# SSD chunk loop: fused clamp-and-mask of the decay matrix, and output transposes deferred by one chunk

A Trainium2 kernel in Tile, reviewed for correctness before it was run.

## The reference

~~~python
import math
import jax, jax.numpy as jnp
from jax import lax
import numpy as np
D_MODEL = 1024
BATCH = 1
SEQ = 1024
DEPTH = 1
N_META = 16
LEAD = 128
PAD = LEAD - N_META
EPS = 1e-6
GLA_HEADS = 4
GLA_DK = D_MODEL // 2
GLA_DV = D_MODEL
GLA_HK = GLA_DK // GLA_HEADS
GLA_HV = GLA_DV // GLA_HEADS
GLA_RANK = 16
GLA_NORMALIZER = 16.0
GLA_CHUNK = 64
SWA_HQ = 16
SWA_HKV = 2
SWA_HD = 64
SWA_GRP = SWA_HQ // SWA_HKV
SWA_WINDOW = 128
SWA_BLOCK = 128
SSD_DINNER = 2 * D_MODEL
SSD_HEADDIM = 64
SSD_HEADS = SSD_DINNER // SSD_HEADDIM
SSD_GROUPS = 4
SSD_HPG = SSD_HEADS // SSD_GROUPS
SSD_DSTATE = 128
SSD_CONV = 4
SSD_CHUNK = 128
SSD_XBC = SSD_DINNER + 2 * SSD_GROUPS * SSD_DSTATE
N_BRANCH = 3
D_FF = 4 * D_MODEL
IN_SIZES = (GLA_DK, GLA_DK, GLA_DV, GLA_DV, GLA_RANK,
            SWA_HQ * SWA_HD, SWA_HKV * SWA_HD, SWA_HKV * SWA_HD,
            SSD_DINNER, SSD_XBC, SSD_HEADS,
            N_BRANCH * D_MODEL)
N_IN = sum(IN_SIZES)
kernel_name = "hybrid_gla_swa_ssd_gated_merge"
def _rmsnorm(x, g):
    xf = x.astype(jnp.float32)
    y = xf * lax.rsqrt(jnp.mean(xf * xf, axis=-1, keepdims=True) + EPS)
    return (y * g.astype(jnp.float32)).astype(x.dtype)
def _gla(q, k, v, r, g_lr, w_gate_up, b_gate_up, norm_w):
    f32 = jnp.float32
    bsz, L, _ = q.shape
    n = L // GLA_CHUNK
    gk = jax.nn.log_sigmoid((g_lr @ w_gate_up).astype(f32) + b_gate_up.astype(f32)) / GLA_NORMALIZER
    def chunk(t, hd):
        return t.astype(f32).reshape(bsz, n, GLA_CHUNK, GLA_HEADS, hd)
    qc = chunk(q, GLA_HK) * (GLA_HK ** -0.5)
    kc = chunk(k, GLA_HK)
    vc = chunk(v, GLA_HV)
    G = jnp.cumsum(chunk(gk, GLA_HK), axis=2)
    G_last = G[:, :, -1]
    q_dec = qc * jnp.exp(G)
    k_inv = kc * jnp.exp(-G)
    causal = jnp.tril(jnp.ones((GLA_CHUNK, GLA_CHUNK), dtype=bool))
    attn = jnp.where(causal, jnp.einsum('bnihd,bnjhd->bnhij', q_dec, k_inv), 0.0)
    o_intra = jnp.einsum('bnhij,bnjhv->bnihv', attn, vc)
    k_end = kc * jnp.exp(G_last[:, :, None] - G)
    chunk_kv = jnp.einsum('bnjhd,bnjhv->bnhdv', k_end, vc)
    decay = jnp.exp(G_last)
    def step(S, inp):
        dec, kv = inp
        return S * dec[..., None] + kv, S
    S0 = jnp.zeros((bsz, GLA_HEADS, GLA_HK, GLA_HV), f32)
    _, S_prev = lax.scan(step, S0, (jnp.moveaxis(decay, 1, 0), jnp.moveaxis(chunk_kv, 1, 0)))
    S_prev = jnp.moveaxis(S_prev, 0, 1)
    o_inter = jnp.einsum('bnihd,bnhdv->bnihv', q_dec, S_prev)
    o = (o_intra + o_inter).reshape(bsz, L, GLA_HEADS, GLA_HV)
    o = o * lax.rsqrt(jnp.mean(o * o, axis=-1, keepdims=True) + EPS) * norm_w.astype(f32)
    o = o * jax.nn.silu(r.astype(f32).reshape(bsz, L, GLA_HEADS, GLA_HV))
    return o.reshape(bsz, L, GLA_DV)
def _swa(q, k, v, sinks):
    f32 = jnp.float32
    bsz, L, _ = q.shape
    nb = L // SWA_BLOCK
    qb = q.reshape(bsz, nb, SWA_BLOCK, SWA_HKV, SWA_GRP, SWA_HD)
    kb = k.reshape(bsz, nb, SWA_BLOCK, SWA_HKV, SWA_HD)
    vb = v.reshape(bsz, nb, SWA_BLOCK, SWA_HKV, SWA_HD)
    def with_prev(t):
        prev = jnp.concatenate([jnp.zeros_like(t[:, :1]), t[:, :-1]], axis=1)
        return jnp.concatenate([prev, t], axis=2)
    kw, vw = with_prev(kb), with_prev(vb)
    s = jnp.einsum('bnqhgd,bnkhd->bnhgqk', qb, kw).astype(f32) * (SWA_HD ** -0.5)
    blk = jnp.arange(nb)[:, None] * SWA_BLOCK
    qpos = blk + jnp.arange(SWA_BLOCK)[None]
    kpos = blk - SWA_BLOCK + jnp.arange(2 * SWA_BLOCK)[None]
    dq = qpos[:, :, None] - kpos[:, None, :]
    allowed = (dq >= 0) & (dq < SWA_WINDOW) & (kpos[:, None, :] >= PAD)
    s = jnp.where(allowed[None, :, None, None], s, -jnp.inf)
    sink = jnp.broadcast_to(sinks.astype(f32).reshape(SWA_HKV, SWA_GRP)[None, None, :, :, None, None],
                            s.shape[:-1] + (1,))
    p = jax.nn.softmax(jnp.concatenate([s, sink], axis=-1), axis=-1)[..., :-1]
    o = jnp.einsum('bnhgqk,bnkhd->bnqhgd', p, vw)
    return o.reshape(bsz, L, SWA_HQ * SWA_HD)
def _ssd(z, xbc, dt_raw, conv_w, conv_b, dt_bias, A_log, D_skip, norm_w, valid):
    f32 = jnp.float32
    bsz, L, _ = z.shape
    n = L // SSD_CHUNK
    xbc = lax.conv_general_dilated(xbc, conv_w[:, None, :], window_strides=(1,),
                                   padding=[(SSD_CONV - 1, 0)],
                                   dimension_numbers=('NWC', 'WIO', 'NWC'),
                                   feature_group_count=SSD_XBC) + conv_b
    xbc = jax.nn.silu(xbc.astype(f32))
    xs = xbc[..., :SSD_DINNER]
    Bm = xbc[..., SSD_DINNER:SSD_DINNER + SSD_GROUPS * SSD_DSTATE]
    Cm = xbc[..., SSD_DINNER + SSD_GROUPS * SSD_DSTATE:]
    dt = jax.nn.softplus(dt_raw.astype(f32) + dt_bias.astype(f32)) * valid[None, :, None].astype(f32)
    A = -jnp.exp(A_log.astype(f32)).reshape(SSD_GROUPS, SSD_HPG)
    xc = xs.reshape(bsz, n, SSD_CHUNK, SSD_GROUPS, SSD_HPG, SSD_HEADDIM)
    Bc = Bm.reshape(bsz, n, SSD_CHUNK, SSD_GROUPS, SSD_DSTATE)
    Cc = Cm.reshape(bsz, n, SSD_CHUNK, SSD_GROUPS, SSD_DSTATE)
    dtc = dt.reshape(bsz, n, SSD_CHUNK, SSD_GROUPS, SSD_HPG)
    a_cs = jnp.cumsum(dtc * A, axis=2)
    xdt = xc * dtc[..., None]
    causal = jnp.tril(jnp.ones((SSD_CHUNK, SSD_CHUNK), dtype=bool))
    seg = a_cs[:, :, :, None] - a_cs[:, :, None, :]
    Lmat = jnp.exp(jnp.where(causal[:, :, None, None], seg, -jnp.inf))
    CB = jnp.einsum('bnlgd,bnsgd->bnlsg', Cc, Bc)
    y_diag = jnp.einsum('bnlsgh,bnsghp->bnlghp', CB[..., None] * Lmat, xdt)
    decay_end = jnp.exp(a_cs[:, :, -1:] - a_cs)
    states = jnp.einsum('bnsgd,bnsghp->bnghpd', Bc, xdt * decay_end[..., None])
    chunk_decay = jnp.exp(a_cs[:, :, -1])
    def step(S, inp):
        dec, st = inp
        return S * dec[..., None, None] + st, S
    S0 = jnp.zeros((bsz, SSD_GROUPS, SSD_HPG, SSD_HEADDIM, SSD_DSTATE), f32)
    _, S_prev = lax.scan(step, S0, (jnp.moveaxis(chunk_decay, 1, 0), jnp.moveaxis(states, 1, 0)))
    S_prev = jnp.moveaxis(S_prev, 0, 1)
    y_off = jnp.einsum('bnlgd,bnghpd->bnlghp', Cc, S_prev) * jnp.exp(a_cs)[..., None]
    y = y_diag + y_off + D_skip.astype(f32).reshape(SSD_GROUPS, SSD_HPG)[:, :, None] * xc
    y = y.reshape(bsz, L, SSD_DINNER) * jax.nn.silu(z.astype(f32))
    y = y.reshape(bsz, L, SSD_GROUPS, SSD_DINNER // SSD_GROUPS)
    y = y * lax.rsqrt(jnp.mean(y * y, axis=-1, keepdims=True) + EPS)
    return y.reshape(bsz, L, SSD_DINNER) * norm_w.astype(f32)
def _layer(x, valid, norm_mix, w_in, b_gate, gla_w_gate_up, gla_b_gate_up, gla_norm, swa_sinks,
           ssd_conv_w, ssd_conv_b, ssd_dt_bias, ssd_A_log, ssd_D, ssd_norm,
           w_branch_gla, w_branch_swa, w_branch_ssd, w_out, norm_mlp, w_mlp_in, w_mlp_out):
    bsz, L, _ = x.shape
    vmask = valid[None, :, None]
    h = _rmsnorm(x, norm_mix)
    proj = h @ w_in
    split_pts = [int(v) for v in np.cumsum(IN_SIZES)[:-1]]
    (g_q, g_k, g_v, g_r, g_lr, s_q, s_k, s_v, m_z, m_xbc, m_dt, gate_logits) = jnp.split(proj, split_pts, axis=-1)
    y_a = _gla(g_q, g_k, g_v, g_r, g_lr, gla_w_gate_up, gla_b_gate_up, gla_norm) @ w_branch_gla
    y_b = _swa(s_q, s_k, s_v, swa_sinks) @ w_branch_swa
    y_c = _ssd(m_z, m_xbc, m_dt, ssd_conv_w, ssd_conv_b, ssd_dt_bias, ssd_A_log, ssd_D, ssd_norm, valid) @ w_branch_ssd
    gates = jax.nn.sigmoid(gate_logits.astype(jnp.float32) + b_gate.astype(jnp.float32))
    gates = gates.reshape(bsz, L, N_BRANCH, D_MODEL)
    merged = gates[:, :, 0] * y_a + gates[:, :, 1] * y_b + gates[:, :, 2] * y_c
    x = x + (merged.astype(x.dtype) @ w_out) * vmask
    h2 = _rmsnorm(x, norm_mlp)
    x = x + (jnp.square(jax.nn.relu(h2 @ w_mlp_in)) @ w_mlp_out) * vmask
    return x
def setup_inputs(seed: int = 0) -> dict:
    key = jax.random.key(seed)
    ks = iter(jax.random.split(key, 32))
    def nrm(shape, scale):
        return jax.random.normal(next(ks), shape, jnp.float32) * scale
    x = nrm((BATCH, SEQ, D_MODEL), 1.0)
    meta_tokens = nrm((N_META, D_MODEL), 1.0)
    norm_mix = 1.0 + nrm((DEPTH, D_MODEL), 0.02)
    w_in = nrm((DEPTH, D_MODEL, N_IN), D_MODEL ** -0.5)
    b_gate = nrm((DEPTH, N_BRANCH * D_MODEL), 0.1)
    gla_w_gate_up = nrm((DEPTH, GLA_RANK, GLA_DK), GLA_RANK ** -0.5)
    gla_b_gate_up = nrm((DEPTH, GLA_DK), 0.1)
    gla_norm = 1.0 + nrm((DEPTH, GLA_HV), 0.02)
    swa_sinks = nrm((DEPTH, SWA_HQ), 0.5)
    ssd_conv_w = nrm((DEPTH, SSD_CONV, SSD_XBC), SSD_CONV ** -0.5)
    ssd_conv_b = nrm((DEPTH, SSD_XBC), 0.02)
    dt0 = jnp.exp(jax.random.uniform(next(ks), (DEPTH, SSD_HEADS), jnp.float32,
                                     minval=math.log(1e-3), maxval=math.log(1e-1)))
    ssd_dt_bias = dt0 + jnp.log(-jnp.expm1(-dt0))
    ssd_A_log = jnp.log(jax.random.uniform(next(ks), (DEPTH, SSD_HEADS), jnp.float32, minval=1.0, maxval=16.0))
    ssd_D = 1.0 + nrm((DEPTH, SSD_HEADS), 0.1)
    ssd_norm = 1.0 + nrm((DEPTH, SSD_DINNER), 0.02)
    w_branch_gla = nrm((DEPTH, GLA_DV, D_MODEL), GLA_DV ** -0.5)
    w_branch_swa = nrm((DEPTH, SWA_HQ * SWA_HD, D_MODEL), (SWA_HQ * SWA_HD) ** -0.5)
    w_branch_ssd = nrm((DEPTH, SSD_DINNER, D_MODEL), SSD_DINNER ** -0.5)
    w_out = nrm((DEPTH, D_MODEL, D_MODEL), D_MODEL ** -0.5)
    norm_mlp = 1.0 + nrm((DEPTH, D_MODEL), 0.02)
    w_mlp_in = nrm((DEPTH, D_MODEL, D_FF), D_MODEL ** -0.5)
    w_mlp_out = nrm((DEPTH, D_FF, D_MODEL), D_FF ** -0.5)
    final_norm = 1.0 + nrm((D_MODEL,), 0.02)
    return {"x": x, "meta_tokens": meta_tokens, "norm_mix": norm_mix, "w_in": w_in, "b_gate": b_gate,
            "gla_w_gate_up": gla_w_gate_up, "gla_b_gate_up": gla_b_gate_up, "gla_norm": gla_norm,
            "swa_sinks": swa_sinks, "ssd_conv_w": ssd_conv_w, "ssd_conv_b": ssd_conv_b,
            "ssd_dt_bias": ssd_dt_bias, "ssd_A_log": ssd_A_log, "ssd_D": ssd_D, "ssd_norm": ssd_norm,
            "w_branch_gla": w_branch_gla, "w_branch_swa": w_branch_swa, "w_branch_ssd": w_branch_ssd,
            "w_out": w_out, "norm_mlp": norm_mlp, "w_mlp_in": w_mlp_in, "w_mlp_out": w_mlp_out,
            "final_norm": final_norm}
def reference(x, meta_tokens, norm_mix, w_in, b_gate, gla_w_gate_up, gla_b_gate_up, gla_norm, swa_sinks,
              ssd_conv_w, ssd_conv_b, ssd_dt_bias, ssd_A_log, ssd_D, ssd_norm,
              w_branch_gla, w_branch_swa, w_branch_ssd, w_out, norm_mlp, w_mlp_in, w_mlp_out, final_norm):
    bsz, seq, d = x.shape
    h = jnp.concatenate([jnp.zeros((bsz, PAD, d), x.dtype),
                         jnp.broadcast_to(meta_tokens.astype(x.dtype)[None], (bsz, N_META, d)),
                         x], axis=1)
    valid = (jnp.arange(LEAD + seq) >= PAD).astype(x.dtype)
    for i in range(DEPTH):
        h = _layer(h, valid, norm_mix[i], w_in[i], b_gate[i], gla_w_gate_up[i], gla_b_gate_up[i], gla_norm[i],
                   swa_sinks[i], ssd_conv_w[i], ssd_conv_b[i], ssd_dt_bias[i], ssd_A_log[i], ssd_D[i], ssd_norm[i],
                   w_branch_gla[i], w_branch_swa[i], w_branch_ssd[i], w_out[i], norm_mlp[i], w_mlp_in[i], w_mlp_out[i])
    h = _rmsnorm(h, final_norm)
    return h[:, LEAD:, :]
_first_inputs = setup_inputs
def setup_inputs(seed=0):
    import zlib
    import numpy as np
    out = dict(_first_inputs(seed))
    spreads = {}
    factors = {'norm_mix': 2.796,
     'gla_b_gate_up': 4.169,
     'gla_norm': 21.832,
     'swa_sinks': 64.0,
     'ssd_conv_b': 17.429,
     'ssd_norm': 41.752,
     'norm_mlp': 10.302,
     'final_norm': 7.907,
     'ssd_D': 8.0}
    for name, (base, spread) in spreads.items():
        noise = np.random.default_rng([zlib.crc32(name.encode()), seed]).standard_normal(out[name].shape)
        drawn = base * np.exp(spread * noise) if base else spread * noise
        out[name] = __import__('jax').numpy.asarray(drawn.astype(out[name].dtype))
    for name, factor in factors.items():
        out[name] = (out[name] * factor).astype(out[name].dtype)
    return out
_narrow_inputs = setup_inputs
def setup_inputs(seed=0):
    out = dict(_narrow_inputs(seed))
    wider = {'gla_norm': 3.88, 'swa_sinks': 4.2, 'ssd_D': 4.63, 'ssd_norm': 3.91, 'final_norm': 3.17}
    for name, times in wider.items():
        mean = out[name].mean()
        out[name] = (mean + times * (out[name] - mean)).astype(out[name].dtype)
    return out
_drawn_inputs = setup_inputs
def setup_inputs(seed=0):
    import zlib
    import numpy as np
    out = dict(_drawn_inputs(seed))
    spreads = {}
    factors = {}
    for name, (base, spread) in spreads.items():
        noise = np.random.default_rng([zlib.crc32(name.encode()), seed]).standard_normal(out[name].shape)
        drawn = base * np.exp(spread * noise) if base else spread * noise
        out[name] = __import__('jax').numpy.asarray(drawn.astype(out[name].dtype))
    for name, factor in factors.items():
        out[name] = (out[name] * factor).astype(out[name].dtype)
    return out
~~~

## The kernel before

This version passed the check below.

Parts that the change does not touch are left out, as marked.

~~~python
from contextlib import ExitStack
import concourse.bass as bass
import concourse.tile as tile
from concourse import mybir
from concourse.masks import make_identity
from concourse._compat import with_exitstack
F32 = mybir.dt.float32
F32R = mybir.dt.float32r
U32 = mybir.dt.uint32
AF = mybir.ActivationFunctionType
ALU = mybir.AluOpType
PSUM = bass.MemoryType.PSUM
DRAM = bass.MemoryType.DRAM
P = 128
D = 1024
KD = D // P
SEQ = 1024
NM = 16
T = NM + SEQ
NT = SEQ // P
EPS = 1e-6
GQ, GK, GV, GR, GLR = 0, 512, 1024, 2048, 3072
SQ, SK, SV = 3088, 4112, 4240
MZ, MX, MDT, GATE = 4368, 6416, 9488, 9520
MB, MC = MX + 2048, MX + 2560
PIECES = ((0, 346), (346, 346), (692, 348))
CONV_PIECES = ((0, 346), (342, 350), (688, 352))
HALVES = ((NM, 512), (NM + 512, 512))
NEG = -1e38
FG, FS, FE, FA, FZ, FD = (0, 0, 0, 2), (0, 2, 1, 2), (0, 1, 0, 0), (1, 1), (2, 1, 2), 0
ZB, ZA, HPG, HPS, HPE = 4, 0, 600, 600, 1500
RB = 3
def up(ap, axis, shape):
    return ap.unsqueeze(axis).broadcast_to(shape)
@with_exitstack
def hybrid_layer_kernel(ctx, tc, x, meta_tokens, norm_mix, w_in, b_gate, gla_w_gate_up, gla_b_gate_up,
# ... lines 37 to 45 left out
    const = ctx.enter_context(tc.tile_pool(name="const", bufs=1))
    wp = ctx.enter_context(tc.tile_pool(name="wp", bufs=2))
    ox = ctx.enter_context(tc.tile_pool(name="ox", bufs=2))
    dram = ctx.enter_context(tc.tile_pool(name="dram", bufs=1, space=DRAM))
    p1 = ctx.enter_context(ExitStack())
    acc = p1.enter_context(tc.tile_pool(name="acc", bufs=3, space=PSUM))
    sm = ctx.enter_context(tc.tile_pool(name="sm", bufs=4))
    def acc_tile():
        return acc.tile([P, 512], F32, tag="acc", name="acc_ps")
    def bank(pool, tag, bufs):
        return pool.tile([P, 512], F32, tag=tag, name=f"ps_{tag}", bufs=bufs)
    def bank_pool(name):
        return tc.tile_pool(name=name, bufs=1, space=PSUM, reuse_waits="tile")
    ident = const.tile([P, P], F32, name="ident")
    make_identity(nc, ident)
    mhalf = const.tile([P, 8], F32, name="mhalf")
    nc.gpsimd.memset(mhalf, -0.5)
    causal = const.tile([P, P], F32, name="causal")
# ... lines 64 to 67 left out
    def rstd_of(ss, n, name, rows=P, cols=1):
        ms = sm.tile([P, 8], F32, tag="ms", name="ms")
        nc.vector.tensor_scalar(ms[:rows, :cols], ss, 1.0 / n, EPS, op0=mult, op1=add)
        rs = sm.tile([P, 8], F32, tag="rs", name=name)
# ... lines 72 to 75 left out
    NV = sum(n for _, n in vec_src)
    vecs = const.tile([P, NV], F32, name="vecs")
    cw = const.tile([P, 4, 24], F32, name="cw")
# ... lines 79 to 85 left out
    ogla = [dram.tile([P, SEQ], F32, name=f"ogla{i}") for i in range(8)]
    oswa = [dram.tile([256, SEQ], F32, name=f"oswa{i}") for i in range(4)]
    ossd = [dram.tile([512, SEQ], F32, name=f"ossd{g}") for g in range(4)]
    gated = [dram.tile([P, SEQ], F32, name=f"gate{i}") for i in range(24)]
    zd = [dram.tile([SEQ, 512], F32, name=f"zd{i}") for i in range(4)]
    acs_d = dram.tile([32, SEQ], F32, name="acs_d")
    dec_d = dram.tile([32, NT], F32, name="dec_d")
    def raw_tile():
        return wp.tile([P, 1024], F32, tag="raw", name="w_raw", bufs=RB)
    def w_split(loads, cols, scales=None):
        hi = wp.tile([P, 2048], F32R, tag="whi", name="w_hi")
        lo = wp.tile([P, 2048], F32R, tag="wlo", name="w_lo")
# ... lines 98 to 112 left out
        return hi, lo
    def w_cols(view, ranges, scales=None):
        tot = sum(n for _, n in ranges)
        def loads(raw, i):
# ... lines 117 to 136 left out
    with p1:
        hp = p1.enter_context(tc.tile_pool(name="hp", bufs=1, side="right"))
        fp = p1.enter_context(tc.tile_pool(name="fp", bufs=2, side="right"))
        hh = [hp.tile([P, T], F32R, name=f"hh{k}") for k in range(KD)]
        hl = [hp.tile([P, T], F32R, name=f"hl{k}") for k in range(KD)]
# ... lines 142 to 160 left out
        def zgen(g):
            for i in range(2):
                w = w_first if g == 0 and i == 0 else zw(g, i)
                for t in range(NT):
                    st = fp.tile([P, 256], F32, tag="gs", name="zst")
# ... lines 166 to 168 left out
        def ggen():
            for i in range(12):
                w = w_cols(w_in_v, ((GATE + i * 256, 256),))
                for j in range(2):
                    for piece in HALVES:
                        def ev(ps, c0, n, ct=2 * i + j):
                            st = fp.tile([P, 512], F32, tag="gs", name="gst")
# ... lines 176 to 189 left out
        with tc.tile_pool(name="n1", bufs=9, reuse_waits="tile") as n1, bank_pool("bn1") as bk:
            def load_rows(src, rows):
                xt = n1.tile([P, D], F32, tag="xt", name="xt")
                nc.sync.dma_start(xt[:rows], src)
                return xt
            def norm_rows(xt, rows):
                h = n1.tile([P, D], F32, tag="h", name="h", bufs=6)
                ss = sm.tile([P, 1], F32, tag="ss", name="ss")
# ... lines 198 to 211 left out
            rows8 = n1.tile([8, P], F32, name="nrows", bufs=1)
            nc.sync.dma_start(rows8, norm_mix[0].rearrange("(k p) -> k p", p=P))
            w_first = zw(0, 0)
            nmix = n1.tile([P, 8], F32, name="nmix", bufs=1)
# ... lines 216 to 219 left out
            rows = n1.tile([P, P], F32, name="vrows", bufs=1)
# ... lines 221 to 227 left out
            rows2 = n1.tile([P, P], F32, name="vrows2", bufs=1)
# ... lines 229 to 241 left out
        def gla():
            gc = es.enter_context(tc.tile_pool(name="gc", bufs=1, reuse_waits="tile"))
            gp = es.enter_context(tc.tile_pool(name="gp", bufs=1, reuse_waits="tile"))
            bk = es.enter_context(bank_pool("bgla"))
            wup = gc.tile([16, 512], F32, name="wup")
            nc.scalar.dma_start(wup, gla_w_gate_up[0])
            reset = gc.tile([P, T], F32, name="reset")
# ... lines 249 to 252 left out
            for i in range(3):
                a = gc.tile([P, P], F32, name=f"at{i}")
                nc.gpsimd.memset(a, 0.0)
                ats.append(a)
            for h in range(4):
                z = gp.tile([P, T], F32, tag="z", name="z")
                az = gp.tile([P, T], F32, tag="az", name="az")
                for c0, n in PIECES:
                    ps = bank(bk, "S", 1)
                    nc.tensor.matmul(ps[:, :n], lhsT=wup[:, h * P:(h + 1) * P], rhs=lrT[0:16, c0:c0 + n],
                                     start=True, stop=True)
                    nc.scalar.activation(az[:, c0:c0 + n], ps[:, :n], AF.Abs, bias=vec("bgk", h))
                    nc.vector.tensor_scalar(z[:, c0:c0 + n], ps[:, :n], vec("bgk", h), 0.0, op0=add, op1=amin)
                nc.scalar.activation(az, az, AF.Exp, scale=-1.0)
                nc.scalar.activation(az, az, AF.Ln, bias=1.0)
                nc.vector.tensor_tensor(z, z, az, sub)
                G = gp.tile([P, T], F32, tag="G", name="G")
# ... lines 270 to 272 left out
                s8 = [P, 8, 64]
                gle = up(Gr[:, :, 0, 63], 2, s8)
                glo = up(Gr[:, :, 1, 63], 2, s8)
                s16 = 1.0 / 16.0
                eg = gp.tile([P, SEQ], F32, tag="az", name="eg")
                nc.scalar.activation(eg, G[:, NM:], AF.Exp, scale=s16)
                kst = gp.tile([P, 8, 2, 64], F32, tag="kst", name="kst")
                kx = gp.tile([P, 8, 2, 64], F32, tag="kx", name="kx")
                ka = gp.tile([P, 8, 64], F32, tag="ka", name="ka")
                km = gp.tile([P, NM], F32, tag="km", name="km")
# ... lines 283 to 292 left out
                dab = gp.tile([P, 8], F32, tag="dab", name="dab")
# ... lines 294 to 296 left out
                vm = gp.tile([NM, 256], F32, tag="vm", name="vm")
                nc.scalar.copy(vm, tm(wv, 0, 256, 0, NM))
                for t in range(NT):
                    vtt = gp.tile([P, 256], F32, tag="vt", name="vt", bufs=8)
                    nc.scalar.copy(vtt, tm(wv, 0, 256, NM + t * P, P))
                    vt.append(vtt)
                wr = w_cols(w_in_v, ((GR + h * 256, 256),))
                rt = []
                for t in range(NT):
                    rtt = gp.tile([P, 256], F32, tag="rt", name="rt", bufs=8)
# ... lines 307 to 309 left out
                kT = gp.tile([P, T], F32, tag="z", name="kT")
                def ek(ps, c0, n):
                    nc.scalar.copy(kT[:, c0:c0 + n], ps)
                fm(wqk, 0, P, PIECES, ek)
                kr = kT[:, NM:].rearrange("p (a b t) -> p a b t", b=2, t=64)
# ... lines 315 to 318 left out
                qd = gp.tile([P, SEQ], F32, tag="qd", name="qd")
# ... lines 320 to 324 left out
                qx = gp.tile([P, 8, 2, 64], F32, tag="qx", name="qx")
                nc.gpsimd.tensor_copy(qx[:, :, 0, :], qdr[:, :, 0, :])
                nc.vector.tensor_tensor(qx[:, :, 1, :], qdr[:, :, 1, :], up(egr[:, :, 0, 63], 2, s8), mult)
                ktm = gp.tile([P, 8, P], F32, tag="ktm", name="ktm")
                for b in range(2):
                    ps = bank(bk, "tr", 1)
                    for i in range(4):
                        nc.tensor.transpose(out=ps[:, i * P:(i + 1) * P],
                                            in_=kst[:, 4 * b + i].rearrange("p b t -> p (b t)"), identity=ident)
                    nc.scalar.copy(ktm[:, 4 * b:4 * b + 4, :].rearrange("p a t -> p (a t)"), ps)
                kmt = gp.tile([NM, P], F32, tag="kmt", name="kmt")
                ps = bank(bk, "tr", 1)
                nc.tensor.transpose(out=ps[:NM, :P], in_=km, identity=ident)
                nc.scalar.copy(kmt, ps[:NM, :P])
                fill(FG[h])
                hpr = tc.high_priority(offset=HPG)
                hpr.__enter__()
                ps = bank(bk, "S", 1)
                nc.tensor.matmul(ps[:, :256], lhsT=kmt, rhs=vm, start=True, stop=True)
                S = gp.tile([P, 256], F32, tag="S", name="S", bufs=2)
                nc.vector.tensor_copy(S, ps[:, :256])
                ogs = []
                for p in range(8):
                    qa = qd[:, p * P:p * P + 64]
                    qb = qd[:, p * P + 64:(p + 1) * P]
                    psA = bank(bk, "at", 1)
                    nc.tensor.matmul(psA[0:64, 0:64], lhsT=ka[:, p, :], rhs=qa, start=True, stop=True)
                    nc.tensor.matmul(psA[:, 64:128], lhsT=kx[:, p].rearrange("p b t -> p (b t)"), rhs=qb,
                                     start=True, stop=True)
                    at = ats[p % 3]
                    nc.vector.copy_predicated(at[0:64, 0:64], causal_u[0:64, 0:64], psA[0:64, 0:64])
                    nc.vector.copy_predicated(at[:, 64:128], causal_u[:, 64:128], psA[:, 64:128])
                    psO = bank(bk, "o", 2)
                    o = psO[:, :256]
                    nc.tensor.matmul(o, lhsT=qx[:, p].rearrange("p b t -> p (b t)"), rhs=S, start=True, stop=False)
                    nc.tensor.matmul(o, lhsT=at, rhs=vt[p], start=False, stop=True)
                    if p < 7:
                        psS = bank(bk, "S", 1)
                        nc.tensor.matmul(psS[:, :256], lhsT=ktm[:, p, :], rhs=vt[p], start=True, stop=True)
                        S2 = gp.tile([P, 256], F32, tag="S", name="S", bufs=2)
                        nc.vector.scalar_tensor_tensor(out=S2, in0=S, scalar=dab[:, p:p + 1], in1=psS[:, :256],
                                                       op0=mult, op1=add)
                        S = S2
                    og = gp.tile([P, 256], F32, tag="og", name="og", bufs=5)
                    ss = sm.tile([P, 1], F32, tag="ss", name="gss")
# ... lines 370 to 373 left out
                    if p % 4 == 3:
                        for c in range(2):
                            ps = bank(bk, "tr", 1)
                            for i in range(4):
                                nc.tensor.transpose(out=ps[:, i * P:(i + 1) * P],
                                                    in_=ogs[p - 3 + i][:, c * P:(c + 1) * P], identity=ident)
                            st = gp.tile([P, 512], F32, tag="st", name="gst", bufs=2)
                            nc.scalar.activation(st, ps, AF.Copy, scale=vec("ngla", c))
                            nc.scalar.dma_start(ogla[2 * h + c][:, (p - 3) * P:(p + 1) * P], st)
                hpr.__exit__(None, None, None)
        def swa():
            sc = es.enter_context(tc.tile_pool(name="sc", bufs=1, reuse_waits="tile"))
            sp = es.enter_context(tc.tile_pool(name="sp", bufs=2, reuse_waits="tile"))
            bk = es.enter_context(bank_pool("bswa"))
            sinks = sc.tile([P, 16], F32, name="sinks")
            nc.scalar.dma_start(sinks, swa_sinks[0].partition_broadcast(P))
            m1 = sc.tile([P, 256], F32, name="m1")
            m0 = sc.tile([P, 144], F32, name="m0")
# ... lines 392 to 401 left out
            kT = sp.tile([P, T], F32, tag="pe", name="skT")
            vT = sp.tile([P, T], F32, tag="pe", name="svT")
            fm(wkv, 0, P, PIECES, lambda ps, c0, n: nc.scalar.copy(kT[:, c0:c0 + n], ps))
            fm(wkv, P, P, PIECES, lambda ps, c0, n: nc.scalar.copy(vT[:, c0:c0 + n], ps))
            kk = []
            for s in range(2):
                src, oth = slice(64 * s, 64 * s + 64), slice(64 - 64 * s, 128 - 64 * s)
                kh = sc.tile([P, T], F32R, name=f"kh{s}")
                kl = sc.tile([P, T], F32R, name=f"kl{s}")
                nc.vector.tensor_copy(kh[src], kT[src])
                nc.scalar.copy(kh[oth], kT[src])
                nc.vector.tensor_tensor(kl[src], kT[src], kh[src].bitcast(F32), sub)
                nc.vector.tensor_tensor(kl[oth], kT[src], kh[src].bitcast(F32), sub)
                kk.append((kh, kl))
            vv = [sc.tile([P, NT, P], F32R, name=f"vv{s}") for s in range(2)]
            vvm = [sc.tile([NM, P], F32R, name=f"vvm{s}") for s in range(2)]
            def vsplit(dst, ps, s):
                nc.scalar.copy(dst[..., 0:64], ps[..., 64 * s:64 * s + 64])
                nc.vector.tensor_tensor(dst[..., 64:128], ps[..., 64 * s:64 * s + 64], dst[..., 0:64].bitcast(F32), sub)
            for b in range(2):
                ps = bank(bk, "tr", 2)
                for i in range(4):
                    t = 4 * b + i
                    nc.tensor.transpose(out=ps[:, i * P:(i + 1) * P], in_=vT[:, NM + t * P:NM + (t + 1) * P],
                                        identity=ident)
                for s in range(2):
                    vsplit(vv[s][:, 4 * b:4 * b + 4, :], ps.rearrange("p (a c) -> p a c", a=4), s)
            ps = bank(bk, "tr", 2)
            nc.tensor.transpose(out=ps[:NM, :P], in_=vT[:, 0:NM], identity=ident)
            for s in range(2):
                vsplit(vvm[s], ps[:NM, :P], s)
            for s in range(2):
                kh, kl = kk[s]
                for jg in range(2):
                    h0 = 8 * s + 4 * jg
                    w = w_cols(w_in_v, ((SQ + h0 * 64, 256),))
                    qq = [sp.tile([P, SEQ], F32R, tag="qq", name="qq", bufs=6) for _ in range(4)]
# ... lines 439 to 449 left out
                    fill(FS[2 * s + jg])
                    for b in range(NT):
                      with tc.high_priority(offset=HPS):
                        swa_block(sp, bk, sinks, m0, m1, kh, kl, vv[s], vvm[s], qq, h0, b)
        def swa_block(sp, bk, sinks, m0, m1, kh, kl, vv, vvm, qq, h0, b):
# ... lines 455 to 459 left out
            pe = sp.tile([P, 4, 256], F32, tag="pe", name="pe")
            mxs = sp.tile([P, 4], F32, tag="mxs", name="mxs")
            zs = sp.tile([P, 4], F32, tag="zs", name="zs")
            for jj in range(2):
                ps = bank(bk, "sc", 2)
                for i in range(2):
                    o, q = ps[:, i * 256:i * 256 + nk], qq[2 * jj + i][:, b * P:(b + 1) * P]
                    nc.tensor.matmul(o, lhsT=q, rhs=kh[:, kc:kc + nk], start=True, stop=False)
                    nc.tensor.matmul(o, lhsT=q, rhs=kl[:, kc:kc + nk], start=False, stop=True)
                for i in range(2):
                    j = 2 * jj + i
# ... lines 471 to 473 left out
            es_ = sp.tile([P, 4], F32, tag="es", name="es")
            nc.vector.tensor_tensor(es_, sinks[:, h0:h0 + 4], mxs, sub)
            nc.vector.tensor_scalar(mxs, mxs, -1.0, None, op0=mult)
            nc.scalar.activation(es_, es_, AF.Exp)
            for j in range(4):
# ... lines 479 to 481 left out
            nc.vector.reciprocal(zs, zs)
            nc.gpsimd.tensor_tensor(pe[:, :, :nk], pe[:, :, :nk], up(zs, 2, [P, 4, nk]), mult)
            pso = bank(bk, "o", 1)
            for ip, (k0, n, v) in enumerate(parts):
                pst = bank(bk, "tr", 2)
                for j in range(4):
                    nc.tensor.transpose(out=pst[:n, j * P:(j + 1) * P], in_=pe[:, j, k0:k0 + n], identity=ident)
                pT = sp.tile([P, 2, 512], F32R, tag="pT", name="pT", bufs=3)
                nc.scalar.copy(pT[:n, 0, :], pst[:n])
                nc.vector.tensor_tensor(pT[:n, 1, :], pst[:n], pT[:n, 0, :].bitcast(F32), sub)
                for u in range(2):
                    nc.tensor.matmul(pso, lhsT=v, rhs=pT[:n, u, :], start=(ip == 0 and u == 0),
                                     stop=(ip == 1 and u == 1))
            t = sp.tile([64, 512], F32, tag="ot", name="ot")
            nc.scalar.copy(t, pso[64:128])
            nc.vector.tensor_tensor(t, pso[0:64], t, add)
            nc.sync.dma_start(oswa[h0 // 4].rearrange("(h d) t -> d h t", d=64)[:, :, b * P:(b + 1) * P],
                              t.rearrange("d (h t) -> d h t", h=4))
        def ssd(g):
            CH = 512
            zfill(1000, g)
            BF = ep.tile([P, T], F32, tag="BF", name="BF")
            CF = ep.tile([P, T], F32, tag="CF", name="CF")
            BT = ep.tile([P, NT + 1, P], F32, tag="BT", name="BT")
            xT = ep.tile([P, NT + 1, CH], F32, tag="xT", name="xT")
            def conv(w, off, ct, dst):
                def ev(ps, c0, n):
                    lead = 4 if c0 else 0
                    d0, m = c0 + lead, n - lead
                    nc.scalar.activation(dst[:, d0:d0 + m], ps[:, lead:], AF.Identity, scale=cw[:, 3, ct:ct + 1],
                                         bias=vec("cb", ct))
                    for j in range(2, -1, -1):
                        sh = 3 - j
# ... lines 515 to 520 left out
            def to_tm(src, dst, c0):
                ps = bank(bk, "tr", 2)
                nc.tensor.transpose(out=ps[:NM, :P], in_=src[:, 0:NM], identity=ident)
                nc.vector.tensor_copy(dst[:NM, NT, c0:c0 + P], ps[:NM, :P])
                for b in range(2):
                    ps = bank(bk, "tr", 2)
                    for i in range(4):
                        t = 4 * b + i
                        nc.tensor.transpose(out=ps[:, i * P:(i + 1) * P], in_=src[:, NM + t * P:NM + (t + 1) * P],
                                            identity=ident)
                    nc.scalar.copy(dst[:, 4 * b:4 * b + 4, c0:c0 + P], ps.rearrange("p (a t) -> p a t", a=4))
            for i in range(2):
                w = w_cols(w_in_v, ((MX + g * CH + i * 256, 256),))
                for j in range(2):
                    xF = ep.tile([P, T], F32, tag="xF", name="xF", bufs=2)
# ... lines 536 to 544 left out
            def tcol(t, a, rows=P):
                return up(tms[:rows, t, a * 32 + 8 * g:a * 32 + 8 * g + 8], 2, [rows, 8, 64])
            cb = ep.tile([P, NT, P], F32, tag="cb", name="cb")
            for b in range(2):
                ps = bank(bk, "tr", 2)
                for i in range(4):
                    cs = slice(NM + (4 * b + i) * P, NM + (4 * b + i + 1) * P)
                    nc.tensor.matmul(ps[:, i * P:(i + 1) * P], lhsT=BF[:, cs], rhs=CF[:, cs], start=True, stop=True)
                nc.vector.tensor_tensor(cb[:, 4 * b:4 * b + 4, :], ps.rearrange("p (a t) -> p a t", a=4),
                                        up(causal, 1, [P, 4, P]), mult)
            xe = ep.tile([P, CH], F32, tag="xe", name="xe", bufs=2)
            nc.vector.tensor_tensor(r3(xe[:NM]), r3(xT[:NM, NT, :]), tcol(NT, 3, NM), mult)
            ps = bank(bk, "y", 3)
            nc.tensor.matmul(ps, lhsT=BT[:NM, NT, :], rhs=xe[:NM], start=True, stop=True)
            S = ep.tile([P, CH], F32, tag="S", name="S", bufs=2)
            nc.vector.tensor_copy(S, ps)
            fill(FE[g])
            if g < 3:
                zfill(8 * FZ[g], g + 1)
            with tc.high_priority(offset=HPE):
                for c in range(NT):
                    cs = slice(NM + c * P, NM + (c + 1) * P)
                    ab = ep.tile([P, 8, P], F32, tag="ab", name="ab", bufs=2)
                    nc.sync.dma_start(ab, acs_d[8 * g:8 * g + 8, c * P:(c + 1) * P].partition_broadcast(P))
                    zt = ep.tile([P, CH], F32, tag="zt", name="zt", bufs=2)
                    nc.sync.dma_start(zt, zd[g][c * P:(c + 1) * P, :])
                    nc.gpsimd.tensor_tensor(ab, ab, up(tms[:, c, 32 + 8 * g:40 + 8 * g], 2, [P, 8, P]), sub)
                    nc.vector.tensor_scalar(ab, ab, 0.0, None, op0=amin)
                    nc.scalar.activation(ab, ab, AF.Exp)
                    nc.vector.tensor_tensor(ab, ab, up(cb[:, c, :], 1, [P, 8, P]), mult)
                    xd = ep.tile([P, CH], F32, tag="xd", name="xd", bufs=2)
                    nc.vector.tensor_tensor(r3(xd), r3(xT[:, c, :]), tcol(c, 0), mult)
                    psD = bank(bk, "y", 3)
                    for h in range(8):
                        nc.tensor.matmul(psD[:, h * 64:(h + 1) * 64], lhsT=ab[:, h, :], rhs=xd[:, h * 64:(h + 1) * 64],
                                         start=True, stop=True)
                    psY = bank(bk, "y", 3)
                    nc.tensor.matmul(psY, lhsT=CF[:, cs], rhs=S, start=True, stop=True)
                    y = ep.tile([P, CH], F32, tag="y", name="y", bufs=2)
                    nc.gpsimd.tensor_tensor(r3(y), r3(xT[:, c, :]), up(db[:, 8 * g:8 * g + 8], 2, s3), mult)
                    t2 = ep.tile([P, CH], F32, tag="t2", name="t2", bufs=1)
                    nc.vector.tensor_tensor(r3(t2), r3(psY), tcol(c, 2), mult)
                    nc.vector.tensor_tensor(y, y, psD, add)
                    nc.vector.tensor_tensor(y, y, t2, add)
                    if c < NT - 1:
                        xe = ep.tile([P, CH], F32, tag="xe", name="xe", bufs=2)
                        nc.gpsimd.tensor_tensor(r3(xe), r3(xT[:, c, :]), tcol(c, 3), mult)
                        psS = bank(bk, "y", 3)
                        nc.tensor.matmul(psS, lhsT=BT[:, c, :], rhs=xe, start=True, stop=True)
                        S2 = ep.tile([P, CH], F32, tag="S", name="S", bufs=2)
                        nc.gpsimd.tensor_tensor(r3(S2), r3(S), up(decb[:, 8 * g:8 * g + 8, c], 2, s3), mult)
                        nc.vector.tensor_tensor(S2, S2, psS, add)
                        S = S2
                    nc.vector.tensor_tensor(y, y, zt, mult)
                    ss = sm.tile([P, 1], F32, tag="ss", name="yss")
                    nc.scalar.activation(zt, y, AF.Square, accum_out=ss)
                    rs = rstd_of(ss, CH, "yrs")
                    nc.scalar.activation(y, y, AF.Copy, scale=rs)
                    ps = bank(bk, "tr", 2)
                    for i in range(4):
                        nc.tensor.transpose(out=ps[:, i * P:(i + 1) * P], in_=y[:, i * P:(i + 1) * P], identity=ident)
                    st = ep.tile([P, CH], F32, tag="st", name="yst", bufs=2)
                    nc.scalar.copy(st, ps)
                    nc.scalar.dma_start(ossd[g].rearrange("(i p) t -> p i t", p=P)[:, :, c * P:(c + 1) * P],
                                        st.rearrange("p (i t) -> p i t", i=4))
        es = ExitStack()
        lrT = es.enter_context(tc.tile_pool(name="gl", bufs=1)).tile([16, T], F32, name="lrT")
        tms = hp.tile([P, NT + 1, P], F32, name="tms")
        with tc.tile_pool(name="dtp", bufs=1, reuse_waits="tile") as dp, bank_pool("bdt") as bk:
            def loads(raw, i):
                rv = raw.rearrange("p (k c) -> p k c", k=KD // 2)
                ks = slice(i * (KD // 2), (i + 1) * (KD // 2))
                nc.gpsimd.memset(rv[:, :, 16:32], 0.0)
                nc.sync.dma_start(rv[:, :, 0:16], w_in_v[:, ks, GLR:GLR + 16])
                nc.sync.dma_start(rv[:, :, 32:64], w_in_v[:, ks, MDT:MDT + 32])
            hi, lo = w_split(loads, KD * 64)
            w = (hi[:, :KD * 64].rearrange("p (k c) -> p k c", k=KD), lo[:, :KD * 64].rearrange("p (k c) -> p k c", k=KD))
            dtb = dp.tile([64, 1], F32, name="dtb")
            nc.scalar.dma_start(dtb[32:64, :], ssd_dt_bias[0].unsqueeze(1))
            an = dp.tile([64, 1], F32, name="an")
            nc.scalar.dma_start(an[32:64, :], ssd_A_log[0].unsqueeze(1))
            r = slice(32, 64)
            nc.scalar.activation(an[r], an[r], AF.Exp)
            nc.vector.tensor_scalar(an[r], an[r], -1.0, None, op0=mult)
            e = dp.tile([64, T], F32, name="dte")
            dt = dp.tile([64, T], F32, name="dt")
            def ev(ps, c0, n):
                nc.scalar.copy(lrT[:, c0:c0 + n], ps[0:16])
                nc.scalar.activation(e[r, c0:c0 + n], ps[r], AF.Abs, bias=dtb[r])
                nc.vector.tensor_scalar(dt[r, c0:c0 + n], ps[r], dtb[r], 0.0, op0=add, op1=amax)
            fm(w, 0, 64, PIECES, ev)
            wv_ = dp.tile([64, T], F32, name="dtw")
            ln = dp.tile([64, T], F32, name="dtl")
            nc.scalar.activation(e[r], e[r], AF.Exp, scale=-1.0)
            nc.vector.tensor_scalar(wv_[r], e[r], 1.0, None, op0=add)
            nc.scalar.activation(ln[r], wv_[r], AF.Ln)
            nc.vector.tensor_tensor(dt[r], dt[r], ln[r], add)
            nc.vector.tensor_scalar(ln[r], wv_[r], -1.0, None, op0=add)
            nc.vector.tensor_tensor(e[r], e[r], ln[r], sub)
            nc.vector.reciprocal(wv_[r], wv_[r])
            nc.vector.tensor_tensor(e[r], e[r], wv_[r], mult)
            nc.vector.tensor_tensor(dt[r], dt[r], e[r], add)
            stk = dp.tile([P, T], F32, name="stk")
            nc.vector.tensor_scalar(ln[r], dt[r], an[r], None, op0=mult)
            rst = dp.tile([64, T], F32, name="rst")
            nc.gpsimd.memset(rst[r], 1.0)
            nc.gpsimd.memset(rst[r, 0:1], 0.0)
            nc.gpsimd.memset(rst[r, NM:].rearrange("p (c t) -> p c t", t=P)[:, :, 0:1], 0.0)
            nc.vector.tensor_tensor_scan(out=stk[r], data0=rst[r], data1=ln[r], initial=0.0, op0=mult, op1=add)
            nc.scalar.copy(stk[0:32], dt[r])
            nc.scalar.activation(stk[64:96], stk[r], AF.Exp)
            sr = stk[r, NM:].rearrange("p (c t) -> p c t", t=P)
            nc.vector.tensor_tensor(wv_[r, NM:].rearrange("p (c t) -> p c t", t=P),
                                    sr[:, :, P - 1:P].broadcast_to([32, NT, P]), sr, sub)
            nc.vector.tensor_scalar(wv_[r, 0:NM], stk[r, 0:NM], stk[r, NM - 1:NM], -1.0, op0=sub, op1=mult)
            nc.scalar.activation(wv_[r], wv_[r], AF.Exp)
            nc.vector.tensor_tensor(stk[96:128], dt[r], wv_[r], mult)
            for t in range(NT + 1):
                ps = bank(bk, "tr", 4)
                c0, n = (NM + t * P, P) if t < NT else (0, NM)
                nc.tensor.transpose(out=ps[:n, :P], in_=stk[:, c0:c0 + n], identity=ident)
                nc.vector.tensor_copy(tms[:n, t, :], ps[:n, :P])
            nc.sync.dma_start(acs_d, stk[r, NM:])
# ... lines 668 to 670 left out
        decb = hp.tile([P, 32, NT], F32, name="decb")
        nc.sync.dma_start(decb, dec_d.partition_broadcast(P))
        db = hp.tile([P, 32], F32, name="db")
        nc.scalar.dma_start(db, ssd_D[0].partition_broadcast(P))
        with es:
            gla()
        fill(FA[0])
        with ExitStack() as es:
            swa()
        fill(FA[1])
        with tc.tile_pool(name="ep", bufs=1, reuse_waits="tile") as ep, bank_pool("bssd") as bk:
# ... lines 682 to 688 left out
        o0 = [ox.tile([P, 2, 512], F32R, tag="o", name="o0") for _ in range(2)]
        for b in range(2):
            o_split(o0[b], o01[0][:, b * 512:(b + 1) * 512])
    with ExitStack() as p2:
        tp = p2.enter_context(tc.tile_pool(name="tp", bufs=2, reuse_waits="tile"))
        op = p2.enter_context(tc.tile_pool(name="op", bufs=22, reuse_waits="tile"))
        mp = p2.enter_context(tc.tile_pool(name="mp", bufs=8, reuse_waits="tile"))
        pp = p2.enter_context(tc.tile_pool(name="pp", bufs=8, space=PSUM, reuse_waits="tile"))
        def ps_tile():
            return pp.tile([P, 512], F32, tag="pp", name="pp_ps")
        def hl_tile():
            return op.tile([P, 2, 512], F32R, tag="o", name="o")
        merged = [mp.tile([P, SEQ], F32, tag="m", name=f"mg{i}") for i in range(8)]
        def mm6(ps, w, j, xs, k, n):
            for t, st, sp_ in ((0, True, False), (1, False, True)):
                lh = w[t][:, k, j * P:(j + 1) * P]
                for b in range(2):
                    nc.tensor.matmul(ps[b], lhsT=lh, rhs=xs[b][:, 0, :], start=(st and k == 0),
                                     stop=(sp_ and k == n - 1))
                    if t == 0:
                        nc.tensor.matmul(ps[b], lhsT=lh, rhs=xs[b][:, 1, :], start=False, stop=False)
        def branch(src, br, wv, first, scales=None):
            o = []
            for k in range(KD):
# ... lines 713 to 718 left out
                else:
                    raw = tp.tile([P, SEQ], F32, tag="h2", name="o_raw", bufs=4)
# ... lines 721 to 726 left out
            for i in range(4):
# ... lines 728 to 732 left out
                for j in range(2):
                    ct = 2 * i + j
                    for b in range(2):
                        g = tp.tile([P, 512], F32, tag="g", name="g", bufs=4)
# ... lines 737 to 744 left out
        def kview(w):
            return w.rearrange("(k p) c -> p k c", p=P)
        branch(ogla, 0, kview(w_branch_gla[0]), True)
        branch([oswa[k // 2][(k % 2) * P:(k % 2 + 1) * P, :] for k in range(KD)], 1, kview(w_branch_swa[0]), False)
        for q in range(2):
            branch([ossd[2 * q + k // 4][(k % 4) * P:(k % 4 + 1) * P, :] for k in range(KD)], 2,
                   kview(w_branch_ssd[0][q * D:(q + 1) * D]), False, [vec("nssd", 8 * q + k) for k in range(KD)])
        mh = []
# ... lines 753 to 759 left out
        for t in range(NT):
            xt = mp.tile([P, D], F32, tag="m", name=f"x2_{t}")
            nc.sync.dma_start(xt, x2d[t * P:(t + 1) * P, :])
            x2.append(xt)
        fnb = tp.tile([P, D], F32, name="fnb", bufs=1)
# ... lines 765 to 781 left out
        def row_rstd(t, sq):
            ss = sm.tile([P, 1], F32, tag="ss", name="ss2")
            nc.scalar.activation(sq, x2[t], AF.Square, accum_out=ss)
            return rstd_of(ss, D, "rs2")
        def norm2(b):
            hs = []
            for t in range(4 * b, 4 * b + 4):
                h = tp.tile([P, D], F32, tag="h2", name="h2", bufs=4)
                rs = row_rstd(t, h)
                nc.vector.tensor_scalar(h, x2[t], rs, None, op0=mult)
                hs.append(h)
            return hs
        def h2_split(hs):
            for k in range(KD):
                ps = ps_tile()
                for t in range(4):
                    nc.tensor.transpose(out=ps[:, t * P:(t + 1) * P], in_=hs[t][:, k * P:(k + 1) * P], identity=ident)
                t = hl_tile()
                evac_split(t[:, 0, :], t[:, 1, :], ps, vec("nmlp", k))
# ... lines 801 to 814 left out
        NB = 16
        for blk in range(NB):
            w = w_cols(wmi_v, ((blk * 256, 256),))
            hid = {}
            for b in range(2):
                if blk == 0 and b == 1:
                    h2_split(norm2(1))
                for j in range(2):
# ... lines 823 to 825 left out
                    rl = tp.tile([P, 512], F32, tag="g", name="rl", bufs=4)
                    nc.scalar.activation(rl, ps, AF.Relu)
                    t = hl_tile()
                    nc.vector.tensor_tensor(rl, rl, rl, mult)
                    nc.scalar.copy(t[:, 0, :], rl)
                    nc.vector.tensor_tensor(t[:, 1, :], rl, t[:, 0, :].bitcast(F32), sub)
                    hid[2 * j + b] = t
# ... lines 833 to 835 left out
            for t in range(NT):
                b, ts = t // 4, slice((t % 4) * P, (t % 4 + 1) * P)
                for n in range(2):
# ... lines 839 to 845 left out
                    if blk == NB - 1:
                        if n == 0:
                            y = tp.tile([P, D], F32, tag="h2", name="yout", bufs=4)
                            sq = sm.tile([P, 2], F32, tag="sq", name="sq")
                        nc.scalar.activation(y[:, c], xs, AF.Square, accum_out=sq[:, n:n + 1])
                if blk == NB - 1:
                    ss = sm.tile([P, 1], F32, tag="ss", name="ss3")
                    nc.vector.tensor_tensor(ss, sq[:, 0:1], sq[:, 1:2], add)
                    rs = rstd_of(ss, D, "rs3")
                    for n in range(2):
                        c = slice(n * 512, (n + 1) * 512)
                        if t < NT - 1 and n == 1:
                            nc.scalar.activation(y[:, c], x2[t][:, c], AF.Copy, scale=rs)
                            nc.gpsimd.tensor_tensor(y[:, c], y[:, c], fnb[:, c], mult)
# ... lines 860 to 863 left out
_INS = ['x', 'meta_tokens', 'norm_mix', 'w_in', 'b_gate', 'gla_w_gate_up', 'gla_b_gate_up', 'gla_norm',
# ... lines 865 to 867 left out
_OUTS = [((1, 1024, 1024), 'float32')]
def kernel(**inputs):
# ... lines 870 to 876 left out
    for name in _INS:
        a = _np.ascontiguousarray(inputs[name])
        arrays[f"in_{name}_dram"] = a
        args.append(nc.dram_tensor(f"in_{name}_dram", a.shape, _mybir.dt.from_np(a.dtype), kind="ExternalInput").ap())
    for i, (shape, dtype) in enumerate(_OUTS):
        dt = _mybir.dt.from_np(_np.dtype(dtype))
        args.append(nc.dram_tensor(f"out_{i}_dram", shape, dt, kind="ExternalOutput").ap())
    with _tile.TileContext(nc, schedule_with_timeline_sim=True) as tc:
        hybrid_layer_kernel(tc, *args)
    r = _run(nc, [arrays], core_ids=[0])
# ... lines 887 to 889 left out
~~~

## The change

The change shortens the per-chunk critical path of the SSD branch. The decay matrix is exponentiated directly. One VectorE `scalar_tensor_tensor` then limits it to 1 and multiplies it by the causally masked `cb`, which saves a full pass over `[P, 8, P]`. The transposes, evacuation and store of a finished chunk move into `y_out`. For chunk `c - 1` they are issued behind chunk `c`'s `psD` matmuls through `tc.issue_after`, so TensorE need not wait for the normalisation tail.

~~~diff
--- before.py
+++ after.py
@@ -560,25 +560,36 @@
             nc.vector.tensor_copy(S, ps)
             fill(FE[g])
             if g < 3:
                 zfill(8 * FZ[g], g + 1)
+            def y_out(c, y):
+                ps = bank(bk, "tr", 2)
+                for i in range(4):
+                    nc.tensor.transpose(out=ps[:, i * P:(i + 1) * P], in_=y[:, i * P:(i + 1) * P], identity=ident)
+                st = ep.tile([P, CH], F32, tag="st", name="yst", bufs=2)
+                nc.scalar.copy(st, ps)
+                nc.scalar.dma_start(ossd[g].rearrange("(i p) t -> p i t", p=P)[:, :, c * P:(c + 1) * P],
+                                    st.rearrange("p (i t) -> p i t", i=4))
             with tc.high_priority(offset=HPE):
                 for c in range(NT):
                     cs = slice(NM + c * P, NM + (c + 1) * P)
                     ab = ep.tile([P, 8, P], F32, tag="ab", name="ab", bufs=2)
                     nc.sync.dma_start(ab, acs_d[8 * g:8 * g + 8, c * P:(c + 1) * P].partition_broadcast(P))
                     zt = ep.tile([P, CH], F32, tag="zt", name="zt", bufs=2)
                     nc.sync.dma_start(zt, zd[g][c * P:(c + 1) * P, :])
                     nc.gpsimd.tensor_tensor(ab, ab, up(tms[:, c, 32 + 8 * g:40 + 8 * g], 2, [P, 8, P]), sub)
-                    nc.vector.tensor_scalar(ab, ab, 0.0, None, op0=amin)
                     nc.scalar.activation(ab, ab, AF.Exp)
-                    nc.vector.tensor_tensor(ab, ab, up(cb[:, c, :], 1, [P, 8, P]), mult)
+                    nc.vector.scalar_tensor_tensor(out=ab, in0=ab, scalar=1.0, in1=up(cb[:, c, :], 1, [P, 8, P]),
+                                                   op0=amin, op1=mult)
                     xd = ep.tile([P, CH], F32, tag="xd", name="xd", bufs=2)
                     nc.vector.tensor_tensor(r3(xd), r3(xT[:, c, :]), tcol(c, 0), mult)
                     psD = bank(bk, "y", 3)
                     for h in range(8):
-                        nc.tensor.matmul(psD[:, h * 64:(h + 1) * 64], lhsT=ab[:, h, :], rhs=xd[:, h * 64:(h + 1) * 64],
-                                         start=True, stop=True)
+                        mm = nc.tensor.matmul(psD[:, h * 64:(h + 1) * 64], lhsT=ab[:, h, :],
+                                              rhs=xd[:, h * 64:(h + 1) * 64], start=True, stop=True)
+                    if c:
+                        with tc.issue_after(mm.ins):
+                            y_out(c - 1, yn)
                     psY = bank(bk, "y", 3)
                     nc.tensor.matmul(psY, lhsT=CF[:, cs], rhs=S, start=True, stop=True)
                     y = ep.tile([P, CH], F32, tag="y", name="y", bufs=2)
                     nc.gpsimd.tensor_tensor(r3(y), r3(xT[:, c, :]), up(db[:, 8 * g:8 * g + 8], 2, s3), mult)
@@ -599,15 +610,10 @@
                     ss = sm.tile([P, 1], F32, tag="ss", name="yss")
                     nc.scalar.activation(zt, y, AF.Square, accum_out=ss)
                     rs = rstd_of(ss, CH, "yrs")
                     nc.scalar.activation(y, y, AF.Copy, scale=rs)
-                    ps = bank(bk, "tr", 2)
-                    for i in range(4):
-                        nc.tensor.transpose(out=ps[:, i * P:(i + 1) * P], in_=y[:, i * P:(i + 1) * P], identity=ident)
-                    st = ep.tile([P, CH], F32, tag="st", name="yst", bufs=2)
-                    nc.scalar.copy(st, ps)
-                    nc.scalar.dma_start(ossd[g].rearrange("(i p) t -> p i t", p=P)[:, :, c * P:(c + 1) * P],
-                                        st.rearrange("p (i t) -> p i t", i=4))
+                    yn = y
+                y_out(NT - 1, yn)
         es = ExitStack()
         lrT = es.enter_context(tc.tile_pool(name="gl", bufs=1)).tile([16, T], F32, name="lrT")
         tms = hp.tile([P, NT + 1, P], F32, name="tms")
         with tc.tile_pool(name="dtp", bufs=1, reuse_waits="tile") as dp, bank_pool("bdt") as bk:
~~~

## The check

The check is the build for the chip, then a run in the instruction-level simulator with its race detector on. The run must end, and the outputs must be finite and agree with the reference within bounds. The ways it can end:

A. it passes
B. a data race: two accesses to the same memory (SBUF, PSUM or DRAM) that nothing orders, a PSUM bank conflict among them
C. a semaphore race: a wait that different increments can meet, or an increment or clear that is not ordered with a wait and can change what the wait sees
D. deadlock or hang: instructions wait on each other for ever, whether the build finds the cycle, the simulator stops, or the run times out
E. NaN or inf turns up in an output or on the way
F. wrong values: finite, but they differ from the reference by more than the check allows
G. a read of memory that was never written or still holds another tile's data, or an access out of bounds
H. the build refuses the kernel: no space, an operand or instruction that the hardware rules do not allow, or a check of the builder such as low-precision accumulation
I. the chip stops the program with an error

## The review, before the run

**Exp before the clamp (least trusted place).** `ab[s, h, l]` is `a_cs[l] - a_cs[s]`. It is at most 0 where `l >= s` and positive in the masked half.

The old code clamped to 0 before `AF.Exp`; the new code does not. `norm_mix` near 2.8 gives `dt_raw` a deviation of about 2.8, and `dt_bias` lies between about -6.9 and -2.25. A middle head then has mean dt near 0.13. With A near 8 and 128 steps the corner exponent is about 130, and strong heads reach several hundred. fp32 exp overflows near 88.7, so `ab` certainly holds +inf in masked cells.

The next instruction is `op0=amin` with `scalar=1.0`, then `op1=mult` with `cb`. min(inf, 1) = 1, and `cb` is already exactly 0 there, because it was multiplied by `causal`. The product is 0, with no inf * 0. No NaN can enter Exp, since both cumulative sums are finite.

In the kept half exp is at most 1, the diagonal gives 1, and the clamp changes nothing. The values that reach the matmul therefore equal the old ones. What remains is whether a simulator check rejects an intermediate inf; the stated condition covers only the outputs.

**`scalar_tensor_tensor` form.** GLA already uses the same keywords. Here `in0` and `out` are the same contiguous fp32 tile at the same elements. `in1` is a two-free-dim broadcast, the same view that the replaced `tensor_tensor` took. All operands start at partition 0. In-place use is elementwise, so it is safe.

**`y`, two slots.** `y(c)` takes the slot of `y(c-2)`. Its last reader is `y_out(c-2)`, traced in trip `c-1` before `y(c)` is first written. `yn` is therefore live with exactly one other `y`, and two buffers suffice. The in-place scaling of `y` by `rs` precedes the transposes as a tracked read-after-write.

**PSUM `y` banks, three slots.** The write order is the seed, then D0, Y0, S0, D1, Y1, S1 and so on. S0 reuses the seed's bank, freed by `tensor_copy(S, ps)`. D(c) can reuse D(c-1)'s bank, freed by `tensor_tensor(y, y, psD, add)`. Nothing on that path needs `y_out(c-1)`.

**Deadlock through `issue_after`.** Transposes of `y(c-1)` now follow the last `psD(c)` matmul. That matmul needs `ab(c)`, `xd(c)` and a free `y` bank. `ab(c)` reuses `ab(c-2)`, released by `psD(c-2)`. None of these depends on `y_out(c-1)`, so the edge closes no cycle. It is a NoSync edge on one engine only; the copy and DMA keep their ordinary dependencies.

**`tr` banks and `st`.** Each has two slots and is used only by `y_out` inside this loop, one per trip. Transposes fill all 512 columns before `nc.scalar.copy(st, ps)`. Tile orders the DMA against reuse of `st`.

**Loop ends.** `if c:` skips trip 0, where `yn` is unset. `y_out(NT - 1, yn)` runs after the loop, still inside the high-priority block. That makes 7 + 1 = 8 stores, each at its own `c * P` columns of `ossd[g]`. `c` and `y` are arguments, so no late closure binding occurs; `g`, `CH`, `bk` and `ep` are in scope.

**`mm`.** It holds the eighth matmul, the last of the group, and `.ins` passes its instruction. A different argument type would fail at build; the description of `issue_after` fits this use.

**Semaphores, space, layout.** All semaphores are generated. No tile is added or enlarged, and the transposed output layout is the same code as before.

Chances: A 56, B 2, C 1, D 4, E 29, F 3, G 1, H 4, I 0.

Forecast: A.

## The result

The version produced NaN or inf.

~~~text
NonfiniteError: dt.float32@ab_9286_set:[[1024, 128], [1, 1024]]_acted has 15578 nonfinite elements, 11.88507080078125%
~~~

## The repair

A later version passed the same check. Against the failing version:

~~~diff
--- before.py
+++ after.py
@@ -570,22 +570,23 @@
                 nc.scalar.dma_start(ossd[g].rearrange("(i p) t -> p i t", p=P)[:, :, c * P:(c + 1) * P],
                                     st.rearrange("p (i t) -> p i t", i=4))
             with tc.high_priority(offset=HPE):
                 for c in range(NT):
                     cs = slice(NM + c * P, NM + (c + 1) * P)
                     ab = ep.tile([P, 8, P], F32, tag="ab", name="ab", bufs=2)
                     nc.sync.dma_start(ab, acs_d[8 * g:8 * g + 8, c * P:(c + 1) * P].partition_broadcast(P))
                     zt = ep.tile([P, CH], F32, tag="zt", name="zt", bufs=2)
                     nc.sync.dma_start(zt, zd[g][c * P:(c + 1) * P, :])
-                    nc.gpsimd.tensor_tensor(ab, ab, up(tms[:, c, 32 + 8 * g:40 + 8 * g], 2, [P, 8, P]), sub)
+                    for h in range(8):
+                        nc.vector.tensor_scalar(ab[:, h, :], ab[:, h, :], tms[:, c, 32 + 8 * g + h:33 + 8 * g + h], 0.0,
+                                                op0=sub, op1=amin)
                     nc.scalar.activation(ab, ab, AF.Exp)
-                    nc.vector.scalar_tensor_tensor(out=ab, in0=ab, scalar=1.0, in1=up(cb[:, c, :], 1, [P, 8, P]),
-                                                   op0=amin, op1=mult)
+                    nc.vector.tensor_tensor(ab, ab, up(cb[:, c, :], 1, [P, 8, P]), mult)
                     xd = ep.tile([P, CH], F32, tag="xd", name="xd", bufs=2)
                     nc.vector.tensor_tensor(r3(xd), r3(xT[:, c, :]), tcol(c, 0), mult)
                     psD = bank(bk, "y", 3)
                     for h in range(8):
                         mm = nc.tensor.matmul(psD[:, h * 64:(h + 1) * 64], lhsT=ab[:, h, :],
                                               rhs=xd[:, h * 64:(h + 1) * 64], start=True, stop=True)
                     if c:
                         with tc.issue_after(mm.ins):
                             y_out(c - 1, yn)
~~~

## Why

**The fault.** The change dropped `nc.vector.tensor_scalar(ab, ab, 0.0, None, op0=amin)` from before `nc.scalar.activation(ab, ab, AF.Exp)`. It put a clamp to 1.0 after the exponential instead, in the `scalar_tensor_tensor` with `op0=amin, op1=mult`.

**The arithmetic.** `ab` is loaded by broadcast from `acs_d`, so cell (s, h, l) holds the cumulative sum at l. The GpSimd `sub` takes away `tms[:, c, 32 + 8 * g:40 + 8 * g]`, the sum at s. Each step adds dt times a negative A, so the sum falls with position.

- For l >= s the difference is at most 0, and Exp gives at most 1.
- For l < s it is positive and grows with the distance. Above about 88.7 the fp32 result is inf.

The second half is the one that `causal` zeroes in `cb`. The old code computed it too, but clamped it to 0 first, so Exp returned 1 there.

**The message.** It names an `ab` tile as 128 rows of 1024 elements, which is `[P, 8, P]`, or 131072 cells. 15578 of them are 11.885 percent, as printed. The masked half has 8 * 128 * 127 / 2 = 65024 cells, so about 24 percent of it overflowed. If all eight heads fell at one rate, that count would mean overflow from a distance of about 66 steps, or roughly 1.34 per step. Heads differ, so this shows only that the size is plausible. The suffix `_acted` fits the output of the activation. The checker thus stopped on an intermediate tile, and the later `amin` did not save the run.

**What the repair does.** The loop over `h` issues `nc.vector.tensor_scalar` with `op0=sub, op1=amin` and the limit 0.0, ahead of Exp. Every exponent is again at most 0, so Exp cannot overflow. The clamp after Exp is then needless, and `nc.vector.tensor_tensor(ab, ab, up(cb[:, c, :], 1, [P, 8, P]), mult)` returns. This cures the fault: no inf is made at all. Kept cells are unaffected, since their exponents were already at most 0.

**What has nothing to do with it.** Moving the subtraction from GpSimd to VectorE, head by head, is not needed for finiteness. It lets subtraction and clamp share one pass by taking the other sum as a `[P, 1]` scalar. Restoring the earlier `amin` line and the plain multiply, with the rest of the change kept, should cure the fault too; not run. `y_out`, `tc.issue_after(mm.ins)` and the `if c:` guard stand in the repaired version, which passed, so the deferred transposes were not at fault.

**Not settled.** The message does not say which group or trip owns the tile, whether the elements are inf or NaN, or where in the tile they lie. That they are +inf in the masked half follows from the code. Whether the final values would have been right with the checker silent was not run.

## On a chip

Nothing shown proves harm on a chip: if VectorE takes min(inf, 1.0) as 1.0, the product with the zeros of `cb` is 0 and the kept cells are unchanged, but this was not run. The Trainium skill (ScalarE: Activation LUTs) gives +Inf for an exp input of +Inf, but not the saturation result for a large finite input. On this evidence only the simulator's check objects.

## The review in hindsight

The review found the cause and chose another letter. It worked the exponent out at about 130 for a middle head and wrote "`ab` certainly holds +inf in masked cells". It left open "whether a simulator check rejects an intermediate inf", but leaned on "the stated condition covers only the outputs".

That step leaned towards an intermediate inf being tolerated, without setting it against the listed cases. Case E reads "NaN or inf turns up in an output or on the way", and an Exp result in `ab` is on the way. Once inf was certain, the harmless `amin` after it could not decide the forecast; 29 for E against 56 for A did not follow from the review's own finding.

The code also gave a hint: several of its other exponentials keep their argument bounded above. The log-sigmoid and softplus parts take `AF.Abs` and then `AF.Exp, scale=-1.0`, the mask constant is the finite `NEG = -1e38`, and the removed line clamped before Exp.

The review's closing of slots, banks and the `issue_after` edge agrees with the later pass, which kept those lines.

## What to carry to other kernels

When a clamp moves from before an exponential to after it, work out the largest argument over all cells, the ones a mask will later zero included. Equal final values are not enough: in this run the simulator's check stopped on an intermediate tile with nonfinite elements, although the next instruction would have limited them. Bound the argument before Exp. To save a pass, fuse the clamp into the subtraction, as `op0=sub, op1=amin` does here.
